# A change to a kernel

A Trainium2 kernel in raw Bass. Each change is traced through the code before it is run; then its result is given, and at the end why.

## The inputs

From the reference program:

~~~python
D_MODEL = 2048
BATCH = 1
SEQ = 256
DEPTH = 1
DEC_BATCH = 8
DEC_SEQ = 1
PAST_LEN = 2048
PAGE_SIZE = 128
HEAD_DIM = 128
HEADS_PER_GROUP = 4
ATT_GROUPS = ((128, 1), (512, 4), (2048, 16))
N_ATT_GROUPS = len(ATT_GROUPS)
N_ATT_HEADS = N_ATT_GROUPS * HEADS_PER_GROUP
ATT_WIDTH = N_ATT_HEADS * HEAD_DIM
ATT_OUT_WIDTH = HEADS_PER_GROUP * HEAD_DIM
ATT_SCALE = HEAD_DIM ** -0.5
ROPE_THETA = 10000.0
QBLOCK = 128
SSM_WIDTH = D_MODEL // 2
SSM_GROUP = 16
SSM_GROUPS = SSM_WIDTH // SSM_GROUP
SSM_STATE = 64
D_FF = ((8 * D_MODEL // 3 + 127) // 128) * 128
IN_WIDTH = 3 * ATT_WIDTH + SSM_WIDTH + 2 * D_MODEL
RMS_EPS = 1e-6
kernel_name = "dilated_attn_s5_gated_macaron_step"
~~~

The reference program's inputs, by name, type and shape:

~~~text
x_prompt: float32 [1, 256, 2048]
x_sample: float32 [8, 1, 2048]
cache_kv_w128: float32 [1, 8, 2, 128, 4, 128]
cache_kv_w512: float32 [1, 8, 2, 512, 4, 128]
cache_kv_w2048: float32 [1, 8, 2, 2048, 4, 128]
state_ssm_re: float32 [1, 8, 64, 64]
state_ssm_im: float32 [1, 8, 64, 64]
ffn1_norm: float32 [1, 2048]
ffn1_w_gate: float32 [1, 2048, 5504]
ffn1_w_up: float32 [1, 2048, 5504]
ffn1_w_down: float32 [1, 5504, 2048]
mix_norm: float32 [1, 2048]
w_in: float32 [1, 2048, 9728]
q_norm: float32 [1, 12, 128]
k_norm: float32 [1, 12, 128]
ssm_lambda_re: float32 [1, 64, 64]
ssm_lambda_im: float32 [1, 64, 64]
ssm_log_dt: float32 [1, 64]
ssm_b_re: float32 [1, 64, 64, 16]
ssm_b_im: float32 [1, 64, 64, 16]
ssm_c_re: float32 [1, 64, 16, 64]
ssm_c_im: float32 [1, 64, 16, 64]
ssm_d: float32 [1, 1024]
glu_w: float32 [1, 1024, 1024]
glu_b: float32 [1, 1024]
w_attn_branch: float32 [1, 512, 2048]
w_ssm_branch: float32 [1, 1024, 2048]
w_out: float32 [1, 2048, 2048]
ffn2_norm: float32 [1, 2048]
ffn2_w_gate: float32 [1, 2048, 5504]
ffn2_w_up: float32 [1, 2048, 5504]
ffn2_w_down: float32 [1, 5504, 2048]
~~~

## The kernel

This version passes the check below. Parts that the changes do not touch are left out, as marked.

~~~python
import numpy as np
import concourse.bass as bass
from concourse import mybir
D = 2048
P = 128
KD = D // P
NT = 256
NS = 8
T = NT + NS
FF = 5504
HD = 128
NSLOT = 4
GROUPS = ((128, 1), (512, 4), (2048, 16))
NG = len(GROUPS)
# ... lines 15 to 17 left out
SC = SW // P
NTILE = 32
STEP = 4
NB = NT // STEP
# ... lines 22 to 49 left out
TB_B, TB_C, TB_K, TB_E, TB_M, TB = 0, 512, 1024, 1536, 2048, 2304
# ... lines 51 to 68 left out
        self.name, self.iters, self.slabs, self.groups = name, iters, slabs, groups
# ... lines 70 to 78 left out
    for name, iters, slabs, groups in ORDER:
# ... lines 80 to 86 left out
def below(n, limit):
    return isinstance(n, int) and n < limit
def loop(eng, ph, body, peel=0, tail=0):
# ... lines 90 to 105 left out
def build_layer(nc, A, O):
# ... lines 107 to 111 left out
    def region(nbytes):
        at = top[0]
# ... lines 114 to 116 left out
    def tile(name, shape, dt=f32, at=None):
        if at is None:
            at = region(4 * int(np.prod(shape[1:])))
        return nc.alloc_sbuf_tensor_at(name, shape, dt, offset=at)
# ... lines 121 to 127 left out
    CH = 4 * KD * T
# ... lines 129 to 133 left out
    ident, mean_w, head_w, ones = (tile(n, [P, P]) for n in ("ident", "mean_w", "head_w", "ones"))
# ... lines 135 to 137 left out
    RX = region(CH)
    x_t = tile("x_t", [P, KD, T], f32, RX)
    u4, att_v, qb1 = tiles(RX, CH, ("u4", [P, NTILE, NS + NB + NS]),
# ... lines 141 to 150 left out
    masks, probs, probs_t, dec_p, dec_diag = tiles(
        RA + CH, CH, ("masks", [P, NG * (P + NT)]), ("probs", [P, NG * (P + NT)]),
        ("probs_t", [P, 9, P]), ("dec_p", [NS * NSLOT, NG * P + NG]), ("dec_diag", [NS * NSLOT, NG, NS * NSLOT]))
    RT = region(5 * 8 * T)
    gate_v, up_v, silu_v, hid_v, sq_v = tiles(RT, 40 * T, *((n, [P, 2, T]) for n in ("gate_v", "up_v", "silu_v", "hid_v", "sq_v")))
    prod = [tile(f"prod{k}", [P, NSLOT, HD], f32, RT + 8 * T * (k + 1)) for k in range(2)]
    squares_v = [sq_v, hid_v]
# ... lines 158 to 163 stand in the diff
    QKV = 4 * (2 * NH * T + 2 * NH * HD)
    RM = region(QKV)
    qk, v_tok = tiles(RM, QKV, ("qk", [P, 2 * NH, T]),
                      ("v_tok", [P, 2, NH * HD]))
    tab0, tab1, z_out, d_tmp, z_in, xs, p_tmp, sv = tiles(
        RM, QKV, ("tab0", [P, TB]), ("tab1", [P, TB]), ("z_out", [P, 2, 4 * NB]), ("d_tmp", [P, 2, 4 * NB]), ("z_in", [P, 2, 4 * NB]),
        ("xs", [P, 2, 4, NS + 1 + NB]), ("p_tmp", [P, 2, 4 * NB]), ("sv", [P, 2, 4 * NB]))
    tab = [tab0, tab1]
    zs_hi, zs_lo, yt_v = tiles(RM, QKV, ("zs_hi", [P, SC, T], f32r), ("zs_lo", [P, SC, T], f32r), ("yt_v", [P, SC, T]))
    RR = region(4 * (SC * T + 2 * T + 2 * 512 + 512))
    RRN = top[0] - RR
    u_t, cs, k_rows, s_rows = tiles(RR, RRN, ("u_t", [P, SC, T]), ("cs", [P, 2, T]), ("k_rows", [P, 2, 512]), ("s_rows", [P, 512]))
    ku = [tile(f"ku{k}", [P, NSLOT * HD], f32, RR + 2048 * k) for k in range(4)]
    vu = [tile(f"vu{k}", [P, NSLOT * HD], f32, RR + 2048 * k) for k in range(6)]
    xnew, xtmp, st_rows = tiles(RR, RRN, ("xnew", [P, 2, 256]), ("xtmp", [P, 3, 256]), ("st_rows", [P, 6, P]))
    em_tab, ctmp, b_in, c_in = tiles(RM, top[0] - RM, ("em_tab", [P, 3, NTILE, NB]),
                                           ("ctmp", [P, 2, NTILE, NB // 2]), ("b_in", [P, 2, NTILE, 16]),
                                           ("c_in", [P, 2, SC, 64]))
    prm, pw, npowi, wf, scr = tiles(RM + 40960, top[0] - RM - 40960, ("prm", [P, 4 * NTILE]), ("pw", [P, 2, NTILE, LAGS]),
                                   ("npowi", [P, NTILE, LAGS]), ("wf", [P, 2, NTILE, STEP]), ("scr", [P, 26, NTILE]))
    vec_rows, prm_rows, log_dt, x0_rows = tiles(RM, 4096, ("vec_rows", [P, P]), ("prm_rows", [P, P]), ("log_dt", [P, 2]),
                                                ("x0_rows", [P, 2, 2, P]))
    BASE2 = 4 * (2 * NTILE * NB + NTILE * NB + 2 * NTILE * NB // 2)
# ... lines 187 to 190 left out
    x0_t = tile("x0_t", [P, 2, NS, NTILE])
    s_new = tile("s_new", [P, 2, NTILE, NS])
    x_fin = tile("x_fin", [P, 2, NTILE])
    sc_dec = tile("sc_dec", [P, NG, NS, NSLOT])
# ... lines 195 to 201 stand in the diff
    pa = nc.alloc_psum_tensor("pa", [P, 4, 512], f32)
    pb = nc.alloc_psum_tensor("pb", [P, 4, 512], f32)
    ssm_tab = nc.dram_tensor("ssm_tab", [SC, P, TB], f32).ap()
    q_dram = nc.dram_tensor("q_dram", [NG * NS, NSLOT * HD], f32).ap()
    kv_dram = nc.dram_tensor("kv_dram", [2, NG, NS, NSLOT * HD], f32).ap()
    x_dram = nc.dram_tensor("x_dram", [P, KD * T], f32).ap()
    def sems(names):
        return [nc.alloc_semaphore(n) for n in names.split()]
    slab_loaded = [nc.alloc_semaphore(f"slab_loaded{k}") for k in range(RING)]
    hi_ready, lo_ready, slab_used, evacuated = sems("hi_ready lo_ready slab_used evacuated")
    const_ready, samples_loaded, vec_loaded, vec_t, vec_ready, rows_t, x_ready = sems(
        "const_ready samples_loaded vec_loaded vec_t vec_ready rows_t x_ready")
    rows_loaded = [nc.alloc_semaphore(f"rows_loaded{k}") for k in range(4)]
    sq_ready, ssq_ready, ssq_zero, xhi_ready, xlo_ready = sems("sq_ready ssq_ready ssq_zero xhi_ready xlo_ready")
    mean_ready, sd_ready, rstd_ready = sems("mean_ready sd_ready rstd_ready")
    gate_ready, silu_ready, hid_ready, acthi_ready, actlo_ready = sems("gate_ready silu_ready hid_ready acthi_ready actlo_ready")
    par_loaded, dt_loaded, dt_rows, prm_t, prm_ready, dt_ready = sems("par_loaded dt_loaded dt_rows prm_t prm_ready dt_ready")
    angles_ready, trig_ready, den_ready, inv_ready, step_done = sems("angles_ready trig_ready den_ready inv_ready step_done")
    tab_stored, e_stored, b_loaded, pre_ready, bb_done, bbt_ready, ca_ready, ca_im_ready, k_done, kbig_ready = sems(
        "tab_stored e_stored b_loaded pre_ready bb_done bbt_ready ca_ready ca_im_ready k_done kbig_ready")
    ca_step, k_step = sems("ca_step k_step")
    d_zero, lags_open = sems("d_zero lags_open")
    u_ready, u4_zero, u4_loaded, spilled, const_loaded = sems("u_ready u4_zero u4_loaded spilled const_loaded")
    head_sq, stat_done, head_sd_ready, head_inv, t1_ready, rot_ready, cos_ready, qk_ready = sems(
        "head_sq stat_done head_sd_ready head_inv t1_ready rot_ready cos_ready qk_ready")
    heads_t, rows_ready, rows_stored, v_new_ready, samples_t, samples_ready, qk_new_ready = sems(
        "heads_t rows_ready rows_stored v_new_ready samples_t samples_ready qk_new_ready")
    ku_loaded = [nc.alloc_semaphore(f"ku_loaded{k}") for k in range(4)]
    qb_loaded = [nc.alloc_semaphore(f"qb_loaded{k}") for k in range(2)]
# ... lines 231 to 244 stand in the diff
    def q_end(name):
        return PH[name].slab0 + PH[name].iters * PH[name].slabs
    XQ = {"q": 0, "k": 6, "v": 12, "gates_a": 18}
# ... lines 248 to 251 left out
    K_STORED, QK_STORED, ROWS_STORED = 48, 80, 144
    SAMPLES = NG * NS * NSLOT
# ... lines 254 to 259 left out
    PV = 4 * (NS + NB)
    block = nc.Block()
    with block:
        @block.sync
        def _(sync):
# ... lines 265 to 324 left out
            for name, col0 in (("u", UOFF), ("q", 0), ("k", NH * HD), ("v", 2 * NH * HD), ("gates_a", GOFF)):
                ph = PH[name]
                for i in range(ph.iters):
                    for j in range(4):
# ... lines 329 to 341 left out
                        if 8 <= q_slab < 32:
# ... lines 343 to 349 left out
                            for g in range(2):
                                row, at = 32 * jj + 16 * g, 64 * (jj % 2) + 16 * s
# ... lines 352 to 403 left out
            def move(n):
                for s, jj, g in moves[:n]:
                    row, at = 32 * jj + 16 * g, 64 * (jj % 2) + 16 * s
# ... lines 407 to 430 left out
            for lo, hi in ((0, 4), (4, 7), (7, 8)):
                c0, c1 = 2 * P * lo, 2 * P * hi
# ... lines 433 to 438 left out
        def _(act):
# ... lines 440 to 496 left out
            def ffn(f):
                names = [f"up{f}0", f"down{f}0", f"up{f}1", f"down{f}1", f"up{f}2", f"single{f}", f"down{f}2"]
                for nm in names:
# ... lines 500 to 512 left out
                    half = ph.slabs // 2
                    def up(i):
                        h, tile0 = HID0[nm] + i, 10 if w == 1 else 2 * i
                        for j in range(ph.slabs):
# ... lines 517 to 533 left out
                            if nm == "up01" and j == 4:
# ... lines 535 to 539 left out
                                for g in range(2):
                                    at = slice(64 * g, 64 * g + 64)
# ... lines 542 to 544 left out
                            if j == ph.slabs - 1:
                                act.wait_ge(hid_ready, h + 1)
                                act.activation(act_hi[:, bass.ds(tile0, w), :], hid_v[:, 0:w], ACT.Copy).then_inc(acthi_ready, 1)
# ... lines 548 to 561 left out
            def head_rows(x, j):
                if j == 3:
                    for e in turned_pairs(x):
                        c0 = 256 * (e % 2)
                        act.wait_ge(heads_t, e - 5)
                        rows = pb[:, 2, :].rearrange("p (a b) -> p a b", a=2)
                        if e >= 12:
                            act.activation(v_tok[:, :, 256 * (e - 12):256 * (e - 11)], rows, ACT.Copy).then_inc(rows_ready, 1)
                            continue
                        if e % 2 == 0 and e > 6:
                            act.wait_ge(rows_stored, 8 * (e - 6))
                        t0 = 1 if e < 8 else 0
                        act.activation(k_rows[:, t0:2, c0:c0 + 256], rows[:, t0:2], ACT.Copy).then_inc(rows_ready, 1)
# ... lines 575 to 581 left out
                if (x, j) == (14, 1):
                    act.wait_ge(samples_t, 1)
                    act.activation(s_rows[0:SAMPLES, 0:2 * HD], pb[0:SAMPLES, 3, 0:2 * HD], ACT.Copy).then_inc(samples_ready, 1)
                if (x, j) == (18, 2):
                    act.wait_ge(samples_t, 2)
                    act.activation(s_rows[0:SAMPLES, 2 * HD:3 * HD], pb[0:SAMPLES, 3, 0:HD], ACT.Copy).then_inc(samples_ready, 1)
            def attention(i, j):
# ... lines 589 to 593 left out
                if i % 2 == 0 and j == 3:
                    act.wait_ge(inv_sum, h + 1)
                    act.activation(probs[:, 0:NG * P], probs[:, 0:NG * P], ACT.Copy, scale=stat[:, 6:7])
                    act.activation(probs[:, NG * P:], probs[:, NG * P:], ACT.Copy, scale=stat[:, 7:8]).then_inc(pn_ready, 1)
                if i % 2 == 1 and j == 1:
                    act.wait_ge(p_t, h + 1)
                    act.activation(probs_t[:, 0:8], pb[:, 0:2, :].rearrange("p a (b c) -> p (a b) c", b=4), ACT.Copy)
                    act.activation(probs_t[:, 8], pb[:, 2, 0:P], ACT.Copy).then_inc(pt_ready, 1)
                if i % 2 == 1 and j == 3:
                    act.wait_ge(att_done, h + 1)
                    act.activation(att_v[:, h, 0:NT], pb[:, 3, 0:NT], ACT.Copy).then_inc(att_read, 1)
                if i == 5 and j == 0:
                    act.wait_ge(dmax_ready, 1)
                    act.activation(dec_p[:], pb[0:32, 3, 0:NG * P + NG], ACT.Exp, bias=stat[0:32, 9:10], scale=SCALE,
                                   accum_out=stat[0:32, 10:11]).then_inc(dexp_ready, 1)
# ... lines 609 to 625 stand in the diff
                        act.wait_ge(y_done, k + 1)
                        act.activation(u4[:, bass.ds(4 * k, 4), 0:NS + NB].rearrange("p (a g) c -> p a g c", g=2),
                                       pb[:, 2:4, P:P + 144].rearrange("p g (a c) -> p a g c", a=2), ACT.Copy)
                        act.activation(x_fin[:, :, bass.ds(4 * k, 4)], xs[:, :, :, NS + NB], ACT.Copy).then_inc(y_read, 1)
                    if j in (1, 4):
# ... lines 631 to 639 left out
                        for ri in range(2):
                            act.activation(sv[:, ri].rearrange("p (a h c) -> p a h c", a=2, h=2), s_ps[:, ri, :, :, 0:NB], ACT.Copy)
                            act.activation(s_new[:, ri, bass.ds(4 * k, 4), :].rearrange("p (a h) c -> p a h c", h=2),
                                           s_ps[:, ri, :, :, NB:NB + NS], ACT.Copy)
                        for ri in range(2):
                            ins = act.activation(xs[:, ri, :, 0:NS], x0_t[:, ri, :, bass.ds(4 * k, 4)].rearrange("p b t -> p t b"), ACT.Copy)
                        ins.then_inc(sv_ready, 1)
                    if isinstance(i, int) and i == ph.iters - 1 and j == 2:
# ... lines 648 to 654 stand in the diff
            def vec_load(k, sem):
                name, row, rows = VEC_LOADS[k]
                src = A[name][0]
                if len(src.shape) == 1:
# ... lines 659 to 707 left out
            for i in range(2):
                for g in range(4):
                    split_hi(PH["attn_branch"], i, g + LEAD)
                    if i == 0:
                        sigmoid(4 * g)
                        if g == 0:
                            act.wait_ge(y_read, SC)
                            for jj in range(4):
                                for gg in range(2):
                                    row, at = 32 * jj + 16 * gg, 64 * (jj % 2) + 48
                                    act.dma_start(yt_v[row:row + 16, :, 3 * NB:4 * NB],
                                                  u4[at:at + 16, 2 * (jj // 2) + gg::4, NS:NS + NB]).then_inc(yt_loaded, 16)
                        sigmoid(4 * g + 2)
                    elif g in (1, 2):
                        if g == 1:
                            act.wait_ge(yt_loaded, 16 * 32)
                            act.wait_ge(yl_loaded, 16 * 8)
                            act.wait_ge(slab_used, q_end("gates_b"))
                        half = slice(4 * g - 4, 4 * g)
                        act.activation(zs_v[:, half], yt_v[:, half], ACT.Gelu_apprx_tanh).then_inc(gelu_ready, 1)
                        act.wait_ge(gelu_ready, g)
                        act.activation(zs_hi[:, half], zs_v[:, half], ACT.Copy).then_inc(zhi_ready, 1)
            def glu(i, ph=PH["glu"]):
                for j in range(4):
                    split_hi(ph, i, j + LEAD)
                    if j % 2 == 1:
# ... lines 734 to 740 left out
                        ins.then_inc(sgl_ready, 1)
                        act.wait_ge(evacuated, ph.group(i, g) + 1)
                        act.activation(s_hi[:, 2 * c:2 * c + 2], up_v[:], ACT.Copy).then_inc(shi_ready, 1)
                    if i == 1 and j == 0:
                        act.wait_ge(st_t, 1)
                        act.activation(st_rows[:, 0:4, :], pb[:, 0, :].rearrange("p (a b) -> p a b", a=4), ACT.Copy)
                        act.activation(st_rows[0:32, 4:6, :], pb[0:32, 1, 0:256].rearrange("p (a b) -> p a b", a=2),
                                       ACT.Copy).then_inc(st_rows_ready, 1)
            loop(act, PH["glu"], glu, 2)
            def merged_hi(c):
                act.wait_ge(m_ready, c + 1)
                act.activation(act_hi[:, bass.ds(2 * c, 2), :], hid_v[:], ACT.Copy).then_inc(acthi_ready, 1)
# ... lines 753 to 770 left out
        def _(dve):
# ... lines 772 to 828 left out
            def lag_table(i):
# ... lines 830 to 835 left out
                for t in range(4):
                    for a in range(2):
                        at = 64 * (t % 2) + 32 * a
# ... lines 839 to 844 left out
            def ffn(f):
                for nm in [f"up{f}0", f"down{f}0", f"up{f}1", f"down{f}1", f"up{f}2", f"single{f}", f"down{f}2"]:
# ... lines 847 to 863 left out
                    half = ph.slabs // 2
                    def up(i):
                        h, a, tile0 = HID0[nm] + i, ACT0[nm] + i, 10 if w == 1 else 2 * i
                        first = nm == "up00" and below(i, 1)
                        for j in range(ph.slabs):
# ... lines 869 to 893 left out
                            if j == ph.slabs - 1:
# ... lines 895 to 899 left out
                                dve.tensor_tensor(act_lo[:, bass.ds(tile0, w), :], hid_v[:, 0:w],
                                                  act_hi[:, bass.ds(tile0, w), :].bitcast(f32), ALU.subtract).then_inc(actlo_ready, 1)
# ... lines 902 to 906 left out
            def u_out(ph, i):
# ... lines 908 to 915 left out
                dve.tensor_tensor(u_t[:, 2 * i:2 * i + 2, NT:T], pa[:, b:b + 2, NT:T],
                                  rstd[:, None, NT:T].to_broadcast([P, 2, NS]), ALU.mult).then_inc(u_ready, 1)
# ... lines 918 to 927 left out
            def attention(i, j):
                h = i // 2
                if i % 2 == 0 and j == 0:
# ... lines 931 to 935 left out
                    dve.scalar_tensor_tensor(probs[:, n0:], pb[:, 1:3, :].rearrange("p a b -> p (a b)")[:, 0:NG * NT], SCALE,
                                             masks[:, n0:], ALU.mult, ALU.add).then_inc(sm_ready, 1)
# ... lines 938 to 945 left out
            dstep = Chain(dve, dec_step)
            def decode(i, j):
# ... lines 948 to 952 left out
                if (i, j) == (5, 1):
                    dve.wait_ge(dexp_ready, 1)
                    dstep(dve.reciprocal(stat[0:32, 11:12], stat[0:32, 10:11]))
                    dstep(dve.tensor_scalar(dec_p[:], dec_p[:], stat[0:32, 11:12], None, ALU.mult))
                    for g in range(NG):
                        ins = dve.tensor_scalar(dec_diag[:, g, :], ident[0:32, 0:32], dec_p[:, n + g:n + g + 1], None, ALU.mult)
                    ins.then_inc(diag_ready, 1)
# ... lines 960 to 966 stand in the diff
                    dve.tensor_tensor(att_new[:, 0], att_new[:, 0], att_new[:, 2], ALU.add).then_inc(dec_ready, 1)
            def gates_b(i, ph=PH["gates_b"]):
                for j in range(8):
                    split_lo(ph, i, j + LEAD)
                    if j in (1, 4):
                        h = j // 4
                        k = 2 * i + h
                        E, M = tab[h][:, E0:M0].rearrange("p (a c) -> p a c", a=2), tab[h][:, M0:TB]
# ... lines 975 to 984 left out
                        dve.tensor_tensor_scan(z_out[:, 1], M, z_in[:, 1], 0.0, ALU.mult, ALU.add).then_inc(scan_ready, 1)
                        dve.wait_ge(zr_ready, k + 1)
                        dve.tensor_tensor_scan(z_out[:, 0], M, z_in[:, 0], 0.0, ALU.mult, ALU.add).then_inc(scan_ready, 1)
                    if j in (2, 5):
                        h = j // 4
                        k = 2 * i + h
                        E = tab[h][:, E0:M0].rearrange("p (a c) -> p a c", a=2)
# ... lines 992 to 995 left out
                        if below(i, 1) and h == 0:
                            dve.wait_ge(xs_zero, 1)
                        else:
# ... lines 999 to 1010 stand in the diff
                        dve.tensor_tensor(att_lo[:, :, cols], att_v[:, :, cols], att_hi[:, :, cols].bitcast(f32),
                                          ALU.subtract).then_inc(att_lo_ready, 1)
                    if j % 4 == 3:
                        g = j // 4
                        if below(i, 1) and g == 0:
                            dve.wait_ge(att_done, NSLOT)
                        times_rstd(gates[:, bass.ds(KD + 4 * i + 2 * g, 2), :], ph, i, g, j).then_inc(evacuated, 1)
# ... lines 1018 to 1034 left out
            for name in ("u", "q", "k", "v", "gates_a"):
                ph = PH[name]
                for i in range(ph.iters):
                    x = XQ.get(name, -99) + i
                    for j in range(4):
# ... lines 1040 to 1048 left out
                        if 0 <= n < len(UNITS):
                            g, b = UNITS[n]
                            dve.wait_ge(prod_ready, n + 1)
                            dve.tensor_reduce(sc_dec[:, g, b, :], prod[n % 2][:], AX.X, ALU.add).then_inc(sc_ready, 1)
# ... lines 1053 to 1056 left out
                        elif j == 3:
                            if 1 <= x <= NH:
                                dve.wait_ge(t1_ready, 2 * x)
                            elif x > NH:
                                dve.wait_ge(heads_t, x - 6)
                            times_rstd(gate_v[:], ph, i, 0, j).then_inc(evacuated, 1)
                            if name == "v":
                                dve.wait_ge(evacuated, pair_group(x) + 1)
                                dve.tensor_copy(v_new[:, i // 2, :, 2 * (i % 2):2 * (i % 2) + 2].rearrange("p b h -> p h b"), gate_v[:, :, NT:T]).then_inc(v_new_ready, 1)
            loop(dve, PH["gates_b"], gates_b, 1, 1)
            ph = PH["attn_branch"]
            for i in range(2):
                for g in range(4):
# ... lines 1070 to 1075 left out
                    if i == 1 and g >= 2:
                        half = slice(4 * g - 8, 4 * g - 4)
                        dve.wait_ge(zhi_ready, g - 1)
                        dve.tensor_tensor(zs_lo[:, half], zs_v[:, half], zs_hi[:, half].bitcast(f32), ALU.subtract).then_inc(zlo_ready, 1)
            ph = PH["glu"]
            for i in range(2):
                for j in range(4):
                    split_lo(ph, i, j + LEAD)
                    if j % 2 == 1:
                        c = 2 * i + j // 2
                        dve.wait_ge(sgl_ready, c + 1)
                        if c:
                            dve.wait_ge(slo_ready, c)
                        dve.tensor_tensor(up_v[:], zs_v[:, 2 * c:2 * c + 2], gate_v[:], ALU.mult).then_inc(evacuated, 1)
                        dve.wait_ge(shi_ready, c + 1)
                        dve.tensor_tensor(s_lo[:, 2 * c:2 * c + 2], up_v[:], s_hi[:, 2 * c:2 * c + 2].bitcast(f32),
                                          ALU.subtract).then_inc(slo_ready, 1)
# ... lines 1093 to 1096 left out
            def ssm_branch(i, ph=PH["ssm_branch"]):
                for j in range(4):
# ... lines 1099 to 1101 left out
                    if j % 2 == 1:
# ... lines 1103 to 1108 left out
                        dve.tensor_tensor(up_v[:, :, 0:NT].rearrange("p u (c s) -> p u s c", s=STEP),
                                          pa[:, b:b + 2, 0:NT].rearrange("p u (s c) -> p u s c", s=STEP),
                                          sig[:, :, 0:NT].rearrange("p u (c s) -> p u s c", s=STEP), ALU.mult).then_inc(prod_s, 1)
                        dve.tensor_tensor(up_v[:, :, NT:T], pa[:, b:b + 2, NT:T], sig[:, :, NT:T], ALU.mult).then_inc(evacuated, 1)
# ... lines 1113 to 1116 left out
                        dve.tensor_tensor(hid_v[:], up_v[:], gates[:, bass.ds(2 * c, 2), :], ALU.add).then_inc(m_ready, 1)
# ... lines 1118 to 1130 left out
        def _(pe):
# ... lines 1132 to 1147 left out
            def first_products(ph):
                pe.wait_ge(lo_ready, 1)
                for half in range(2):
                    pe.wait_ge(xlo_ready, half + 1)
# ... lines 1152 to 1201 left out
            def ssm_table(i, j):
                if j == 3:
                    pe.wait_ge(pre_ready, i + 1)
                    if not below(i, 1):
                        pe.wait_ge(bbt_ready, i)
                    for a in range(2):
                        for ri in range(2):
                            m = 2 * a + ri
                            pe.transpose(pb[:, 0, m * P:(m + 1) * P], pre[:, ri, 2 * a:2 * a + 2].rearrange("p t s c -> p (t s c)"), ident[:])
# ... lines 1211 to 1217 stand in the diff
                        pe.wait_ge(kbig_ready, i)
                    pe.sem_inc(lags_open, 1)
                    for wide, ri in ((True, 0), (False, 0), (False, 1), (True, 1)):
                        for t in range(4):
                            for g in range(2):
                                at = slice(64 * g, 64 * g + 64)
                                if wide:
                                    ins = pe.matmul(pb[32 * t:32 * t + 32, 2 + g, 0:64], pre[at, ri, t, 2:4].rearrange("p s c -> p (s c)"),
# ... lines 1226 to 1287 left out
            def heads_to_rows(x, j):
                if j == 3:
                    for e in turned_pairs(x):
# ... lines 1291 to 1302 left out
                        ins.then_inc(heads_t, 1)
# ... lines 1304 to 1308 left out
                if (x, j) == (18, 2):
                    pe.wait_ge(v_new_ready, 6)
                    pe.wait_ge(samples_ready, 1)
                    pe.transpose(pb[0:SAMPLES, 3, 0:HD], v_new[:].rearrange("p g b h -> p (g b h)"), ident[:]).then_inc(samples_t, 1)
            def attention(i, j):
# ... lines 1314 to 1329 left out
                if i % 2 == 1 and j == 2:
                    pe.wait_ge(pt_ready, h + 1)
                    pe.wait_ge(*((att_read, h) if h else (samples_ready, 2)))
                    if h == 3:
                        pe.wait_ge(dec_ready, 1)
# ... lines 1335 to 1345 left out
            def decode(i, j):
                if (i, j) == (4, 2):
                    pe.wait_ge(sc_ready, len(UNITS))
                    pe.wait_ge(kq_ready, 1)
                    pe.wait_ge(att_read, 2)
# ... lines 1351 to 1356 left out
                if (i, j) == (6, 2):
                    pe.wait_ge(diag_ready, 1)
                    pe.wait_ge(att_read, 3)
# ... lines 1360 to 1363 left out
            def gates_b(i, ph=PH["gates_b"]):
                for j in range(8):
# ... lines 1366 to 1368 left out
                    if j in (4, 7):
                        h = 0 if j == 4 else 1
                        k = 2 * i + h
                        pe.wait_ge(xr_ready, k + 1)
# ... lines 1373 to 1391 stand in the diff
                        k = 2 * i + h
                        pe.wait_ge(tab_loaded[h], 16 * i + 16)
                        if below(i, 1) and h == 0:
                            pe.wait_ge(u4_loaded, 16 * 48)
                        else:
                            pe.wait_ge(pv_read, k)
                        for m in range(4):
                            for half, g in ((0, 0), (1, 1), (0, 1), (1, 0)):
                                at, c0 = slice(64 * half, 64 * half + 64), TB_B + m * P + 64 * g
# ... lines 1401 to 1417 stand in the diff
            for c in range(2):
                turn_in(c)
            ffn(0)
            for name in ("u", "q", "k", "v", "gates_a"):
                ph = PH[name]
                for i in range(ph.iters):
# ... lines 1424 to 1445 left out
            for i in range(2):
                for j in range(4):
                    if j % 2 == 0:
                        open_group(ph, i, j // 2)
                    pe.wait_ge(zlo_ready, j % 2 + 1)
# ... lines 1451 to 1460 left out
            def ssm_branch(i, ph=PH["ssm_branch"]):
                for j in range(4):
                    if j % 2 == 0:
                        open_group(ph, i, j // 2)
                    if below(i, 1):
                        pe.wait_ge(slo_ready, 2 * (j % 2) + 2)
# ... lines 1467 to 1479 left out
        def _(pool):
            def squares(r, after):
# ... lines 1482 to 1485 left out
                for c in range(8):
# ... lines 1487 to 1489 left out
                    pool.tensor_tensor(ssq[:], ssq[:], squares_v[c % 2][:], ALU.add).then_inc(ssq_ready, 1)
                    after(c)
            def parameters():
# ... lines 1493 to 1513 left out
                tt(S(11), S(14), S(15), ALU.add).then_inc(den_ready, 1)
# ... lines 1515 to 1583 left out
            pool.memset(ident[:], 0.0).then_inc(ssq_zero, 1)
# ... lines 1585 to 1610 left out
            def heads(x):
                for u in range(2):
# ... lines 1613 to 1621 left out
                    pool.tensor_tensor(qk[:, n], qk[:, n], silu_v[:, u], ALU.add).then_inc(qk_ready, 1)
            def store_prompt(kv, g):
# ... lines 1624 to 1626 left out
                if g == 0:
                    pool.dma_start(dst, src[:, 1]).then_inc(rows_stored, 16)
                else:
                    pool.dma_start(dst.rearrange("(t p) c -> p t c", p=P), src if kv else src[:]).then_inc(rows_stored, 16)
# ... lines 1631 to 1642 left out
            pool.dma_start(q_dram.rearrange("r (h d) -> (r h) d", h=NSLOT), s_rows[0:SAMPLES, 0:HD]).then_inc(rows_stored, 16)
            pool.dma_start(kv_dram[0].rearrange("g b (h d) -> (g b h) d", h=NSLOT), s_rows[0:SAMPLES, HD:2 * HD]).then_inc(rows_stored, 16)
# ... lines 1645 to 1649 left out
            pool.dma_start(kv_dram[1].rearrange("g b (h d) -> (g b h) d", h=NSLOT), s_rows[0:SAMPLES, 2 * HD:3 * HD]).then_inc(rows_stored, 16)
            q_s = qk[:, 0:NH, NT:T].rearrange("p (g h) b -> p g b h", g=NG)
            k_s = qk[:, NH:2 * NH, NT:T].rearrange("p (g h) b -> p g b h", g=NG)
            pool.tensor_tensor(kq[:], q_s, k_s, ALU.mult).then_inc(kq_ready, 1)
            pool.wait_ge(att_done, NSLOT)
            pool.wait_ge(rows_stored, ROWS_STORED)
            pool.memset(xs[:, :, :, NS:NS + 1], 0.0).then_inc(xs_zero, 1)
# ... lines 1657 to 1666 stand in the diff
                        pool.wait_ge(xr_ready, k)
                    pool.tensor_tensor(p_tmp[:, 0], sv[:, 0], E[:, 0], ALU.mult).then_inc(zr_step, 1)
                    pool.wait_ge(zr_step, 4 * k + 1)
                    pool.tensor_tensor(p_tmp[:, 1], sv[:, 1], E[:, 1], ALU.mult).then_inc(zr_step, 1)
                    pool.wait_ge(zr_step, 4 * k + 2)
                    pool.tensor_tensor(z_in[:, 0], p_tmp[:, 0], p_tmp[:, 1], ALU.add).then_inc(zr_ready, 1)
# ... lines 1673 to 1683 left out
            for jj in range(4):
                for g in range(2):
                    row, at = 32 * jj + 16 * g, 64 * (jj % 2)
                    pool.dma_start(yt_v[row:row + 16, :, NT:T], u4[at:at + 16, 2 * (jj // 2) + g::4, 0:NS]).then_inc(yl_loaded, 16)
            pool.wait_ge(pv_done, NS)
# ... lines 1689 to 1697 left out
            pool.wait_ge(yt_loaded, 16 * 32)
            pool.wait_ge(yl_loaded, 16 * 8)
# ... lines 1700 to 1702 left out
            for ri, (sample, prompt) in enumerate((("ssm_re_s", "ssm_re_p"), ("ssm_im_s", "ssm_im_p"))):
                pool.dma_start(O[sample][0].rearrange("(k b) (t g) s -> (b t) k (g s)", k=2, g=2),
                               st_rows[:, 2 * ri:2 * ri + 2, :]).then_inc(rows_stored, 16)
                pool.dma_start(O[prompt][0, 0].rearrange("(t g) s -> t (g s)", g=2), st_rows[0:32, 4 + ri, :]).then_inc(rows_stored, 16)
            squares(2, lambda c: None)
            pool.wait_ge(rows_stored, ROWS_STORED + 64)
# ... lines 1709 to 1727 left out
~~~

## The check

Each version is built for the chip and then run in the instruction-level simulator with its race detector on. The run must end, and the outputs must be finite and agree with the reference within bounds. A version can fail by a data race, a semaphore race, a deadlock, NaN or inf, wrong values, a read of memory that it has not written, or a refusal by the build. The simulator fills memory that was never written with NaN and refuses most reads of bytes that still belong to an earlier tile. The race detector takes semaphore waits and drains, with what follows from them, as order. Queue order serves between TensorE's matmuls and transposes, except in the row-tile case below; on another engine it does not order a compute instruction's write after an earlier compute instruction's read, whatever the distance. It also counts as data races, when nothing orders them, two engines on one PSUM bank and 32-partition quadrant, reads included; two matmuls from different row tiles of one tiling mode into one bank and quadrant; and two Pool instructions in which different Q7 cores both read or both write the same 16 partitions, the cores being counted from each operand's start partition. A wait on an engine's compute instruction covers its earlier compute instructions. Most reads of SBUF or PSUM bytes last written under another tensor's name are refused, padding included.

## Change 1, to the kernel above

~~~diff
--- before.py
+++ after.py
@@ -158,6 +158,8 @@
     att_hi, att_lo = tiles(RT + 8 * T, 32 * T, ("att_hi", [P, NSLOT, T], f32r), ("att_lo", [P, NSLOT, T], f32r))
     RQ = region(8 * T)
     ssq = tile("ssq", [P, 2, T], f32, RQ)
+    p_diag = [tile(f"p_diag{g}", [P, (NSLOT * NS + 3) * NS], f32, (RT, RT + 32 * T, RQ)[g]) for g in range(NG)]
+    pv_rows = tile("pv_rows", [P, HD], f32, RT + 1120)
     qb0 = tile("qb0", [P, NSLOT * HD], f32, RT + 32 * T)
     qb = [qb0, qb1]
     head_sd = tile("head_sd", [P, 2, T], f32, RQ)
@@ -195,7 +197,6 @@
     kq = tile("kq", [P, NG, NS, NSLOT])
     v_new = tile("v_new", [P, NG, NS, NSLOT])
     qk_new = tile("qk_new", [P, 2, NG, NS, NSLOT])
-    pt_dec = tile("pt_dec", [P, NG, NS * NSLOT])
     att_new = tile("att_new", [P, NG, NS * NSLOT])
     stat = tile("stat", [P, 16])
     a_t = tile("a_t", [P, 2, NTILE])
@@ -231,14 +232,14 @@
     vu_loaded = [nc.alloc_semaphore(f"vu_loaded{k}") for k in range(2)]
     prod_ready, sc_ready, kq_ready, ds_done, dmax_ready, dexp_ready, dec_step, diag_ready, dt_done, dec_ready = sems(
         "prod_ready sc_ready kq_ready ds_done dmax_ready dexp_ready dec_step diag_ready dt_done dec_ready")
-    vs_ready, v_step, v_sum_ready, pv_done, pv_read = sems("vs_ready v_step v_sum_ready pv_done pv_read")
+    pv_done, pv_read = sems("pv_done pv_read")
     s_done, sm_ready, sm_step, nmax_ready, exp_ready, inv_sum, pn_ready, p_t, pt_ready, att_done, att_read = sems(
         "s_done sm_ready sm_step nmax_ready exp_ready inv_sum pn_ready p_t pt_ready att_done att_read")
     tab_loaded = [nc.alloc_semaphore(f"tab_loaded{k}") for k in range(2)]
     xs_zero, su_done, sv_ready, zr_ready, zi_step, zr_step, scan_ready, xi_ready, xr_ready, y_done, y_read = sems(
         "xs_zero su_done sv_ready zr_ready zi_step zr_step scan_ready xi_ready xr_ready y_done y_read")
-    yt_loaded, yl_loaded, gelu_ready, zhi_ready, zlo_ready, sgl_ready, shi_ready, slo_ready = sems(
-        "yt_loaded yl_loaded gelu_ready zhi_ready zlo_ready sgl_ready shi_ready slo_ready")
+    y_open, pv_added, pv_t, yt_loaded, yl_loaded, gelu_ready, zhi_ready, zlo_ready, sgl_ready, shi_ready, slo_ready = sems(
+        "y_open pv_added pv_t yt_loaded yl_loaded gelu_ready zhi_ready zlo_ready sgl_ready shi_ready slo_ready")
     xnew_step, st_t, st_rows_ready = sems("xnew_step st_t st_rows_ready")
     att_hi_ready, att_lo_ready, sig_ready, prod_s, m_ready, x_back = sems("att_hi_ready att_lo_ready sig_ready prod_s m_ready x_back")
     yt_ready, yrow_ready, stored = sems("yt_ready yrow_ready stored")
@@ -609,17 +610,6 @@
             def gates_b(i, ph=PH["gates_b"]):
                 for j in range(8):
                     split_hi(ph, i, j + LEAD)
-                    if j in (0, 3):
-                        h = j // 3
-                        k = 2 * i + h
-                        act.wait_ge(vu_loaded[h], 48 * i + 48)
-                        if below(i, 1) and h == 0:
-                            act.wait_ge(dec_ready, 1)
-                        for g in range(NG):
-                            for hh in range(NSLOT):
-                                v = vu[3 * h + g][:, hh * HD:(hh + 1) * HD]
-                                ins = act.activation(v, v, ACT.Copy, scale=pt_dec[:, g, bass.ds(NSLOT * k + hh, 1)])
-                        ins.then_inc(vs_ready, 1)
                     if j in (4, 7):
                         h = 0 if j == 4 else 1
                         k = 2 * i + h
@@ -648,7 +638,7 @@
                         act.wait_ge(att_read, NSLOT)
                         act.activation(att_hi[:, :, 0:NT], att_v[:, :, 0:NT], ACT.Copy).then_inc(att_hi_ready, 1)
                     if isinstance(i, int) and i == ph.iters - 1 and j == 6:
-                        act.wait_ge(pv_read, NS)
+                        act.wait_ge(pv_added, 1)
                         act.activation(att_hi[:, :, NT:T], att_v[:, :, NT:T], ACT.Copy).then_inc(att_hi_ready, 1)
             def sigmoid(c):
                 act.activation(gates[:, bass.ds(c, 2), :], gates[:, bass.ds(c, 2), :], ACT.Sigmoid).then_inc(sig_ready, 1)
@@ -960,7 +950,13 @@
                 if (i, j) == (6, 3):
                     dve.wait_ge(dt_done, 1)
                     dve.wait_ge(v_new_ready, 6)
-                    dve.tensor_copy(pt_dec[:].rearrange("p a b -> p (a b)"), pb[:, 3, 0:96])
+                    dve.wait_ge(heads_t, 12)
+                    for g in range(NG):
+                        ins = dve.memset(p_diag[g][:], 0.0)
+                    dstep(ins)
+                    for g in range(NG):
+                        dve.tensor_copy(p_diag[g][:, 0:NSLOT * NS * NS].rearrange("p (h c) -> p h c", h=NSLOT)[:, :, 0::NS + 1],
+                                        pb[:, 3, 32 * g:32 * g + 32].rearrange("p (b h) -> p h b", h=NSLOT))
                     dstep(dve.tensor_tensor(att_new[:].rearrange("p g (b h) -> p g b h", b=NS),
                                             pb[:, 3, P:P + 96].rearrange("p (g b h) -> p g b h", g=NG, b=NS), v_new[:], ALU.mult))
                     dstep(dve.tensor_tensor(att_new[:, 0], att_new[:, 0], att_new[:, 1], ALU.add))
@@ -999,12 +995,19 @@
                             dve.wait_ge(y_read, k)
                         dve.tensor_tensor(xs[:, 1, :, NS + 1:NS + 1 + NB], d_tmp[:, 0].rearrange("p (t c) -> p t c", t=4),
                                           d_tmp[:, 1].rearrange("p (t c) -> p t c", t=4), ALU.add).then_inc(xi_ready, 1)
-                    if j in (2, 6):
+                    if j in (2, 5):
                         h = j // 4
                         k = 2 * i + h
                         dve.wait_ge(pv_done, k + 1)
-                        dve.tensor_tensor(att_v[:, :, bass.ds(NT + k, 1)], pb[:, 0, PV:PV + NSLOT, None],
-                                          att_new[:, 0, bass.ds(NSLOT * k, NSLOT), None], ALU.add).then_inc(pv_read, 1)
+                        if below(i, 1) and h == 0:
+                            dve.tensor_copy(pv_rows[:], pb[:, 0, PV:PV + HD]).then_inc(pv_read, 1)
+                        else:
+                            dve.wait_ge(pv_read, k)
+                            dve.tensor_tensor(pv_rows[:], pb[:, 0, PV:PV + HD], pv_rows[:], ALU.add).then_inc(pv_read, 1)
+                    if isinstance(i, int) and i == ph.iters - 1 and j == 6:
+                        dve.wait_ge(pv_t, 1)
+                        dve.tensor_tensor(att_v[:, :, NT:T], pb[:, 1, PV:PV + P].rearrange("p (h c) -> p h c", h=NSLOT)[:, :, 0:NS],
+                                          att_new[:, 0].rearrange("p (b h) -> p h b", h=NSLOT), ALU.add).then_inc(pv_added, 1)
                     if isinstance(i, int) and i == ph.iters - 1 and j in (3, 6):
                         cols = slice(0, NT) if j == 3 else slice(NT, T)
                         dve.wait_ge(att_hi_ready, 1 if j == 3 else 2)
@@ -1211,7 +1214,7 @@
                     for ri in range(2):
                         ins = pe.transpose(pb[:, 1, ri * P:(ri + 1) * P], c_cur[:, ri].rearrange("p g s -> p (g s)"), ident[:])
                     ins.then_inc(bb_done, 1)
-                if j == 7:
+                if j == 6:
                     pe.wait_ge(ca_ready, i + 1)
                     pe.wait_ge(ca_im_ready, i + 1)
                     if not below(i, 1):
@@ -1373,19 +1376,36 @@
                         pe.wait_ge(xi_ready, k + 1)
                         if not (below(i, 1) and h == 0):
                             pe.wait_ge(y_read, k)
+                        def y_out(a, half, g):
+                            return pb[64 * half:64 * half + 64, 2 + g, P + a * (NS + NB):P + (a + 1) * (NS + NB)]
+                        def from_chunk(a, half, g, **flags):
+                            at, c0 = slice(64 * half, 64 * half + 64), TB_K + (2 * a + g) * P + 64 * half
+                            return pe.matmul(y_out(a, half, g), tab[h][at, c0:c0 + 64], u4[at, 4 * k + 2 * a + g, 0:NS + NB], **flags)
+                        def from_state(a, half, g, ri, **flags):
+                            at, c0 = slice(64 * g, 64 * g + 64), TB_C + (2 * (2 * a + half) + ri) * 64
+                            return pe.matmul(y_out(a, half, g), tab[h][at, c0:c0 + 64], xs[at, ri, 2 * a + half, 0:NS + NB], **flags)
+                        for g in range(2):
+                            for half in range(2):
+                                ins = from_chunk(0, half, g, start=True, stop=False)
+                                if half != g:
+                                    ins.then_inc(y_open, 1)
+                        for ri in range(2):
+                            for half in range(2):
+                                from_state(0, half, half, ri, start=False, stop=ri == 1)
+                        pe.wait_ge(y_open, 4 * k + 2)
                         for a in range(2):
-                            def y_out(half, g):
-                                return pb[64 * half:64 * half + 64, 2 + g, P + a * (NS + NB):P + (a + 1) * (NS + NB)]
-                            for g in range(2):
-                                c0 = TB_K + (2 * a + g) * P
-                                pe.matmul(pb[:, 2 + g, P + a * (NS + NB):P + (a + 1) * (NS + NB)], tab[h][:, c0:c0 + P],
-                                          u4[:, 4 * k + 2 * a + g, 0:NS + NB], start=True, stop=False)
                             for ri in range(2):
-                                for g, half in ((0, 0), (1, 1), (0, 1), (1, 0)):
-                                    t = 2 * a + half
-                                    at, c0 = slice(64 * g, 64 * g + 64), TB_C + (2 * t + ri) * 64
-                                    ins = pe.matmul(y_out(half, g), tab[h][at, c0:c0 + 64], xs[at, ri, t, 0:NS + NB],
-                                                    start=False, stop=ri == 1)
+                                for half in range(2):
+                                    ins = from_state(a, half, 1 - half, ri, start=a == 1 and ri == 0, stop=a == 0 and ri == 1)
+                                    if (a, ri) == (1, 1):
+                                        ins.then_inc(y_open, 1)
+                        for ri in range(2):
+                            for half in range(2):
+                                from_state(1, half, half, ri, start=ri == 0, stop=False)
+                        pe.wait_ge(y_open, 4 * k + 4)
+                        for g in range(2):
+                            for half in range(2):
+                                ins = from_chunk(1, half, g, start=False, stop=True)
                         ins.then_inc(y_done, 1)
                     if j in (1, 4):
                         h = j // 4
@@ -1401,17 +1421,22 @@
                                 ins = pe.matmul(pb[64 * g:64 * g + 64, half, m * (NS + NB):(m + 1) * (NS + NB)], tab[h][at, c0:c0 + 64],
                                                 u4[at, bass.ds(4 * k + 2 * (m // 2) + g, 1), NS:2 * NS + NB], start=True, stop=True)
                         ins.then_inc(su_done, 1)
-                    if j in (2, 6):
+                    if j in (2, 5):
                         h = j // 4
                         k = 2 * i + h
-                        pe.wait_ge(v_sum_ready, k + 1)
-                        if below(i, 1) and h == 0:
-                            pe.wait_ge(att_read, NSLOT)
+                        pe.wait_ge(vu_loaded[h], 48 * i + 48)
+                        if k == 0:
+                            pe.wait_ge(dec_ready, 1)
                         pe.wait_ge(sv_ready, k + 1)
-                        for hh in range(NSLOT):
-                            ins = pe.matmul(pb[:, 0, PV + hh:PV + hh + 1], vu[3 * h][:, hh * HD:(hh + 1) * HD], ones[:, 0:1],
-                                            start=True, stop=True)
+                        for g in range(NG):
+                            for hh in range(NSLOT):
+                                c0 = (NS * hh + k) * NS
+                                ins = pe.matmul(pb[32 * hh:32 * hh + 32, 0, PV:PV + HD], p_diag[g][:, c0:c0 + 32],
+                                                vu[3 * h + g][:, hh * HD:(hh + 1) * HD], start=g == 0, stop=g == NG - 1)
                         ins.then_inc(pv_done, 1)
+                    if (i, j) == (3, 6):
+                        pe.wait_ge(pv_read, NS)
+                        pe.transpose(pb[:, 1, PV:PV + P], pv_rows[:], ident[:]).then_inc(pv_t, 1)
             pe.wait_ge(const_ready, 2)
             pe.wait_ge(vec_loaded, 16)
             pe.transpose(pb[:, 3, 0:KD], vec_rows[0:KD, :], ident[0:KD, 0:KD]).then_inc(vec_t, 1)
@@ -1657,10 +1682,6 @@
             def gates_b(i):
                 for h in range(2):
                     k = 2 * i + h
-                    pool.wait_ge(vs_ready, k + 1)
-                    pool.tensor_tensor(vu[3 * h][:], vu[3 * h][:], vu[3 * h + 1][:], ALU.add).then_inc(v_step, 1)
-                    pool.wait_ge(v_step, k + 1)
-                    pool.tensor_tensor(vu[3 * h][:], vu[3 * h][:], vu[3 * h + 2][:], ALU.add).then_inc(v_sum_ready, 1)
                     E = tab[h][:, E0:M0].rearrange("p (a c) -> p a c", a=2)
                     pool.wait_ge(sv_ready, k + 1)
                     if not (below(i, 1) and h == 0):
~~~

### Trace

1. Hunks in order.
 - Memory: `p_diag[g]` is added, [128, 280] f32 (1120 bytes), at RT, RT + 32T and RQ. `pv_rows` (512 bytes) is added at RT + 1120. `pt_dec` goes.
 - Semaphores: `vs_ready`, `v_step`, `v_sum_ready` go; `y_open`, `pv_added`, `pv_t` come.
 - ScalarE: the in-place scaling of `vu` goes; att_hi's decode columns wait on `pv_added`.
 - VectorE (6,3): `heads_t` wait, three memsets, three strided copies from bank 3 of `pb`.
 - VectorE gates_b: PV sums into `pv_rows` at j 2 and 5, then the final add from bank 1 at j 6.
 - TensorE ssm_table: a block moves from j 7 to j 6.
 - TensorE y block: K=128 chunk matmuls are split into 64-row tiles, ordered by `y_open`.
 - TensorE PV: 12 matmuls into four column tiles of bank 0, plus a transpose into bank 1.
 - Pool: the two `vu` additions go.

2. Are the removed waits matched? `vs_ready`, `v_step` and `v_sum_ready` had setters and waiters only in removed lines among those printed. The `vu` loads are now waited by TensorE itself: `pe.wait_ge(vu_loaded[h], 48 * i + 48)`. `vu` reuse is guarded by left-out lines.

3. Is the diagonal right? The copy writes index 64h + 9b. For head hh and sample k the slice begins at 64hh + 8k and takes 32 columns. Sample k lands at m = k; sample k+1 lands at m = k+9, at least 9; sample k-1 would be k-9, below 0. Rows 0..7 of each 32 therefore hold only row k. For hh=3, k=7 the slice is 248..280, which ends exactly at the tile's 280 and is covered by the memset. Rows 8..31 collect other products, but the final add takes `[:, :, 0:NS]`. The arithmetic holds.

4. PSUM for PV: PV = 4·72 = 288, and 288+128 = 416 fits the 512 columns. Each hh has its own quadrant, so `start=g == 0` clears none of the other heads' bits. `sv_ready` k+1 is waited first, so ScalarE has finished reading bank 0. The next su matmuls wait `pv_read` k. The transpose into bank 1 follows `pv_read` 8, with sv_ready 8 already seen at j 5. Bank conflicts close here.

5. y block, row tiles. `from_chunk(0, half, g)` uses row tile half, and `from_state` uses row tile g. Where half == g the row tile is the same and queue order serves. Where half != g, the first pair increments `y_open` twice and TensorE waits 4k+2. The cross states of a=0 and then a=1 share one row tile; a=1, ri=1 increments twice more; the wait is 4k+4 before the cross chunks. For k=0 the waits are 2 and 4; for k=3, 14 and 16; for k=7, 30 and 32. Each start of a=1 comes after a=0 is complete in that bank and quadrant, so the cleared bits harm nothing. This closes.

6. Is there a cycle at the end? At (3,6) TensorE waits pv_read 8, set by VectorE at j 5. VectorE j 6 waits `pv_t`; ScalarE j 6 waits `pv_added`; VectorE then waits att_hi_ready 2. The chain runs one way and no loop appears.

7. Are the earlier owners of the new bytes done at (6,3)? `gate_v` was last turned for the v heads; `heads_t` 12 (e = 6..17, from `e - 5`) covers that. `qb0` was read by Pool's products, all of which VectorE waited for through `prod_ready`. `head_sd` belongs to the q/k norm, before those transposes. The decode pass reaches no obvious open reader. `pv_rows` ends at RT + 1632, inside gate_v's 2112 bytes and clear of p_diag[0].

8. Who writes those bytes during gates_b, while `p_diag` must live until k=7? T = 264. `att_hi, att_lo = tiles(RT + 8 * T, 32 * T, ...)`: each is 4·264·4 = 4224 = 16T bytes, so the pair exactly fills RT+2112 .. RT+10560. p_diag[1] lies at RT+8448 .. RT+9568, inside that span. With att_lo second, it spans RT+6336 .. RT+10560: slot 2 starts at RT+8448, exactly on p_diag[1], and slot 3 at RT+9504, on its last 64 bytes.

9. When is that written? In gates_b at i = 3 (`ph.iters - 1`; the transpose's `(3, 6)` agrees), j = 3, `cols = slice(0, NT)`: `dve.tensor_tensor(att_lo[:, :, cols], ...)`. This overwrites floats 0..255 and 264..279 of p_diag[1]. The last reader is TensorE at i=3, j=5, k=7: `p_diag[g][:, c0:c0 + 32]` with g=1, c0 = 56, 120, 184, 248. Every one of those slices is overwritten.

10. Could an order save it? VectorE at j 3 has waited `pv_done` 7 from j 2, which covers k=6 but not k=7. Its next wait on PV, pv_done 8, comes at j 5. So nothing printed holds the write until after the k=7 read. TensorE's read waits on `vu_loaded`, `sv_ready` 8 and, before that, `pv_read` 7, which VectorE set at j 2, before the att_lo write. `xi_ready` 7 also comes from j 2. The values of LEAD and the lines of `split_lo` are left out, so a wait on a later split could place the write first; then the read would meet att_lo's bytes under another name. On the printed waits the pair is unordered.

11. The other two tiles: p_diag[0] and `pv_rows` end before RT+2112, where att_hi begins, and no printed gates_b line writes gate_v. p_diag[2] in RQ meets `ssq` again in `squares(2)`, which Pool traces after gates_b. The ssm_table move to j 6 depends on left-out lines and settles nothing.

12. Weighing: the overlap of p_diag[1] with the att tiles is certain, and the printed waits do not make the order correct on every run. The forecast is a data race between VectorE's att_lo write at (3,3) and TensorE's k=7 read at (3,5). A refused read of att_lo's bytes is the second candidate, if a hidden wait orders the write first; wrong values come third.

Verdict before the run: it fails with a data race (chance of passing: 5 in 100).

### Result

The version failed with a data race.

~~~text
RaceCondition: Single-core race (core 0)
READ(p_diag1_90) without proper synchronization with prior op WRITE(att_lo_87) which is DVE instruction #897, but this READ is only synchronized with DVE instructions through #895.
Prior Instruction I-6347 : DVE TensorTensor wait:S[att_hi_ready]>=1 out=[dt.float32r@att_lo_87_set:[[1056, 128], [264, 4], [1, 256]]] in=[dt.float32@att_v_62_set:[[1056, 128], [264, 4], [1, 256]], dt.float32@att_hi_86_set:[[1056, 128], [264, 4], [1, 256]]] op=AluOpType.subtract  update:S[att_lo_ready]++1
Current Instruction I-14122 :  PE Matmult out=[dt.float32@pb_set+288:[[2048, 32], [1, 128]]] in=[dt.float32@vu4_120_set:[[512, 128], [1, 128]], dt.float32@p_diag1_90_set+56:[[280, 128], [1, 32]]] start_tensor_calc=False stop_tensor_calc=False tile_size=(128, 32) tile_position=(0, 0) 
~~~

## Trying a fix

Steps 8 to 10 found it: the message's WRITE is VectorE's `att_lo` subtract after `att_hi_ready` 1; its READ is TensorE's k=7 slice, `p_diag1` columns 56 to 88. `p_diag[1]` needs bytes outside the att tiles; the second row of `k_rows`, once stored, offers them above `vu`.

~~~diff
--- before.py
+++ after.py
@@ -159,5 +159,4 @@
     RQ = region(8 * T)
     ssq = tile("ssq", [P, 2, T], f32, RQ)
-    p_diag = [tile(f"p_diag{g}", [P, (NSLOT * NS + 3) * NS], f32, (RT, RT + 32 * T, RQ)[g]) for g in range(NG)]
     pv_rows = tile("pv_rows", [P, HD], f32, RT + 1120)
     qb0 = tile("qb0", [P, NSLOT * HD], f32, RT + 32 * T)
@@ -178,4 +177,5 @@
     ku = [tile(f"ku{k}", [P, NSLOT * HD], f32, RR + 2048 * k) for k in range(4)]
     vu = [tile(f"vu{k}", [P, NSLOT * HD], f32, RR + 2048 * k) for k in range(6)]
+    p_diag = [tile(f"p_diag{g}", [P, (NSLOT * NS + 3) * NS], f32, (RT, RR + 4 * (SC * T + 2 * T + 512), RQ)[g]) for g in range(NG)]
     xnew, xtmp, st_rows = tiles(RR, RRN, ("xnew", [P, 2, 256]), ("xtmp", [P, 3, 256]), ("st_rows", [P, 6, P]))
     em_tab, ctmp, b_in, c_in = tiles(RM, top[0] - RM, ("em_tab", [P, 3, NTILE, NB]),
@@ -952,4 +952,5 @@
                     dve.wait_ge(v_new_ready, 6)
                     dve.wait_ge(heads_t, 12)
+                    dve.wait_ge(rows_stored, ROWS_STORED)
                     for g in range(NG):
                         ins = dve.memset(p_diag[g][:], 0.0)
~~~

`p_diag[1]` moves to RR+12608 .. RR+13728, above `vu`, which ends at RR+12288, and inside `k_rows[:, 1]`. The wait for `rows_stored` 144 puts the memset after the stores that read `k_rows`; Pool issues them before `kq_ready`, which TensorE needs at (4, 2), so no cycle is expected. Risks are a left-out user of those bytes, and a fault after k=7 that this one hid. No printed line points to either, so a pass is likely. Chance of passing: 82 in 100.

The patched version passed the check.

The run confirms that the new place and the added wait together pass; it tested neither hunk alone, and the patched version was not run on a chip. The patch cures the fault and keeps the change. Its price is an overlap with `k_rows`: VectorE at (6, 3) now waits for every counted store, that of `kv_dram[1]` from `s_rows` included. That RR+12608 is the start of `k_rows[:, 1]` rests on the left-out `tiles` packing without gaps, and that nothing else uses those bytes meanwhile rests on left-out lines too; only the run supports it.

## Why change 1 failed

The rule is that an engine's write and another engine's read of the same bytes must be ordered by semaphores, directly or through other waits; it comes from the message and from the Trainium skill's page "Trainium Architecture — The Big Picture", where engines synchronize only through semaphores. Here the order would also have to put the write after the read, since the weights are still needed. Before the change `pt_dec` had its own storage, so the same `att_lo` write hit no live data. On a chip the weights could already be overwritten, giving wrong sums (not run).

The trace in hindsight. The forecast was right, by the real cause. Steps 8 to 10 decided it.

Step 9 is false in "Every one of those slices is overwritten": the slice 248..279 loses only 248..255 and 264..279, and floats 256..263 are spared. The other three slices are overwritten whole.

Step 10 left open whether a hidden wait in `split_lo` orders the write first; the message settles that none does. Step 7 on `qb0` and `head_sd`, and step 11 on the `ssm_table` move, rested on left-out lines; the patched version keeps that move and passes. The trace named no second fault, and the run showed none.

To carry over. When a new long-lived tile is placed by offset over scratch space, compute its byte span against every other tile there, and see that waits keep every other tile's reads and writes of those bytes before its first write or after its last reader, writes made in only one trip included.
